# A change to a kernel

A Trainium2 kernel in Tile. Each change is traced through the code before it is run; then its result is given, and at the end why.

## The reference

~~~python
import jax
import jax.numpy as jnp
from jax import lax
import numpy as np
D_MODEL = 1024
BATCH = 1
SEQ = 2048
DEPTH = 1
CHUNK = 64
HEAD_DIM = 64
D_RWKV = 512
D_ATT = 512
D_MIX = D_RWKV + D_ATT
N_RWKV_HEADS = D_RWKV // HEAD_DIM
N_ATT_HEADS = D_ATT // HEAD_DIM
LORA_W = 64
LORA_A = 64
N_LEFT_CHUNKS = 8
BAND = (N_LEFT_CHUNKS + 1) * CHUNK
REL_CLIP = 128
N_REL = CHUNK + REL_CLIP
RMS_EPS = 1e-6
GN_EPS = 64e-5
D_SHIFT = 4 * D_RWKV + LORA_W + LORA_A
D_IN = D_SHIFT + 4 * D_ATT
kernel_name = 'hybrid_rwkv7_chunkattn_adaln_trunk'
def rms_norm(x, g):
    x32 = x.astype(jnp.float32)
    y = x32 * lax.rsqrt(jnp.mean(x32 * x32, axis=-1, keepdims=True) + RMS_EPS)
    return y.astype(x.dtype) * g
def token_shift(p, mu):
    prev = jnp.pad(p, ((0, 0), (1, 0), (0, 0)))[:, :-1]
    return p + mu * (prev - p)
def rwkv7_step(state, inp):
    r_t, w_t, k_t, v_t, a_t, b_t = inp
    sa = jnp.einsum('bhij,bhj->bhi', state, a_t)
    state = state * w_t[:, :, None, :] + sa[..., None] * b_t[:, :, None, :] + v_t[..., None] * k_t[:, :, None, :]
    y = jnp.einsum('bhij,bhj->bhi', state, r_t)
    return state, y
def rwkv7_mix(ps, w0, w2, a0, a2, k_k, k_a, r_k, lnx_g, lnx_b):
    b_, s_, _ = ps.shape
    f32 = jnp.float32
    r, k, v, g, wd, ad = jnp.split(ps, [D_RWKV, 2 * D_RWKV, 3 * D_RWKV, 4 * D_RWKV, 4 * D_RWKV + LORA_W], axis=-1)
    w_log = -jax.nn.softplus(-(w0 + jnp.tanh(wd) @ w2).astype(f32)) - 0.5
    decay = jnp.exp(-jnp.exp(w_log))
    a = jax.nn.sigmoid((a0 + ad @ a2).astype(f32))
    heads = lambda t: t.astype(f32).reshape(b_, s_, N_RWKV_HEADS, HEAD_DIM)
    r, k, v, decay, a = heads(r), heads(k), heads(v), heads(decay), heads(a)
    kk = k * k_k.astype(f32).reshape(N_RWKV_HEADS, HEAD_DIM)
    kk = kk / jnp.maximum(jnp.sqrt(jnp.sum(kk * kk, axis=-1, keepdims=True)), 1e-12)
    k = k * (1.0 + (a - 1.0) * k_a.astype(f32).reshape(N_RWKV_HEADS, HEAD_DIM))
    seq_first = lambda t: jnp.moveaxis(t, 1, 0)
    state0 = jnp.zeros((b_, N_RWKV_HEADS, HEAD_DIM, HEAD_DIM), f32)
    _, y = lax.scan(rwkv7_step, state0, (seq_first(r), seq_first(decay), seq_first(k), seq_first(v), seq_first(-kk), seq_first(kk * a)))
    y = jnp.moveaxis(y, 0, 1)
    mean = jnp.mean(y, axis=-1, keepdims=True)
    yc = y - mean
    y = yc * lax.rsqrt(jnp.mean(yc * yc, axis=-1, keepdims=True) + GN_EPS)
    y = y.reshape(b_, s_, D_RWKV) * lnx_g.astype(f32) + lnx_b.astype(f32)
    bonus = jnp.sum(r * k * r_k.astype(f32), axis=-1, keepdims=True) * v
    y = y + bonus.reshape(b_, s_, D_RWKV)
    return y.astype(ps.dtype), g
def chunk_band_attention(q, k, v, q_g, k_g, rel_bias):
    b_, s_, _ = q.shape
    nc = s_ // CHUNK
    pad = N_LEFT_CHUNKS * CHUNK
    def heads(t):
        return t.reshape(b_, s_, N_ATT_HEADS, HEAD_DIM).transpose(0, 2, 1, 3)
    q = heads(rms_norm(q.reshape(b_, s_, N_ATT_HEADS, HEAD_DIM), q_g).reshape(b_, s_, D_ATT))
    k = heads(rms_norm(k.reshape(b_, s_, N_ATT_HEADS, HEAD_DIM), k_g).reshape(b_, s_, D_ATT))
    v = heads(v)
    qc = q.reshape(b_, N_ATT_HEADS, nc, CHUNK, HEAD_DIM)
    def band(t):
        tp = jnp.pad(t, ((0, 0), (0, 0), (pad, 0), (0, 0))).reshape(b_, N_ATT_HEADS, nc + N_LEFT_CHUNKS, CHUNK, HEAD_DIM)
        return jnp.concatenate([tp[:, :, i:i + nc] for i in range(N_LEFT_CHUNKS + 1)], axis=3)
    kb, vb = band(k), band(v)
    s = jnp.einsum('bhnqd,bhnkd->bhnqk', qc, kb).astype(jnp.float32) * (HEAD_DIM ** -0.5)
    dist = jnp.arange(CHUNK)[:, None] + pad - jnp.arange(BAND)[None, :]
    rel_idx = jnp.clip(dist, -(CHUNK - 1), REL_CLIP) + (CHUNK - 1)
    bias = rel_bias[:, rel_idx].astype(jnp.float32)
    valid = (jnp.arange(nc)[:, None] * CHUNK + jnp.arange(BAND)[None, :] - pad) >= 0
    s = s + bias[None, :, None]
    s = jnp.where(valid[None, None, :, None, :], s, -1e30)
    p = jax.nn.softmax(s, axis=-1).astype(v.dtype)
    o = jnp.einsum('bhnqk,bhnkd->bhnqd', p, vb)
    return o.reshape(b_, N_ATT_HEADS, s_, HEAD_DIM).transpose(0, 2, 1, 3).reshape(b_, s_, D_ATT)
def setup_inputs(seed: int = 0) -> dict:
    key = jax.random.key(seed)
    ks = jax.random.split(key, 22)
    n = lambda i, shape: jax.random.normal(ks[i], shape, jnp.float32)
    L = DEPTH
    return {
        'x': n(0, (BATCH, SEQ, D_MODEL)),
        'c': n(1, (BATCH, D_MODEL)),
        'norm_g': 1.0 + 0.1 * n(2, (L, D_MODEL)),
        'w_ada': n(3, (L, D_MODEL, 3 * D_MODEL)) * (0.5 * D_MODEL ** -0.5),
        'b_ada': 0.02 * n(4, (L, 3 * D_MODEL)),
        'w_in': n(5, (L, D_MODEL, D_IN)) * (D_MODEL ** -0.5),
        'mu_shift': jax.random.uniform(ks[6], (L, D_SHIFT), jnp.float32),
        'w0': -1.0 + 0.5 * n(7, (L, D_RWKV)),
        'w2': n(8, (L, LORA_W, D_RWKV)) * (0.5 * LORA_W ** -0.5),
        'a0': 0.5 * n(9, (L, D_RWKV)),
        'a2': n(10, (L, LORA_A, D_RWKV)) * (0.5 * LORA_A ** -0.5),
        'k_k': 0.85 + 0.05 * n(11, (L, D_RWKV)),
        'k_a': 1.0 + 0.05 * n(12, (L, D_RWKV)),
        'r_k': 0.1 * n(13, (L, N_RWKV_HEADS, HEAD_DIM)),
        'lnx_g': 1.0 + 0.1 * n(14, (L, D_RWKV)),
        'lnx_b': 0.02 * n(15, (L, D_RWKV)),
        'q_norm_g': 1.0 + 0.1 * n(16, (L, HEAD_DIM)),
        'k_norm_g': 1.0 + 0.1 * n(17, (L, HEAD_DIM)),
        'rel_bias': 0.5 * n(18, (L, N_ATT_HEADS, N_REL)),
        'w_out': n(19, (L, D_MIX, D_MODEL)) * (D_MIX ** -0.5),
    }
def reference(x, c, norm_g, w_ada, b_ada, w_in, mu_shift, w0, w2, a0, a2, k_k, k_a, r_k, lnx_g, lnx_b, q_norm_g, k_norm_g, rel_bias, w_out):
    c_act = jax.nn.silu(c)
    for l in range(DEPTH):
        mod = c_act @ w_ada[l] + b_ada[l]
        shift, scale, gate = jnp.split(mod, 3, axis=-1)
        h = rms_norm(x, norm_g[l]) * (1.0 + scale[:, None, :]) + shift[:, None, :]
        proj = h @ w_in[l]
        ps = token_shift(proj[..., :D_SHIFT], mu_shift[l])
        pa = proj[..., D_SHIFT:]
        y_r, g_r = rwkv7_mix(ps, w0[l], w2[l], a0[l], a2[l], k_k[l], k_a[l], r_k[l], lnx_g[l], lnx_b[l])
        q, ka, va, g_a = jnp.split(pa, 4, axis=-1)
        y_a = chunk_band_attention(q, ka, va, q_norm_g[l], k_norm_g[l], rel_bias[l])
        y = jnp.concatenate([y_r * jax.nn.silu(g_r), y_a * jax.nn.silu(g_a)], axis=-1)
        x = x + gate[:, None, :] * (y @ w_out[l])
    return x
_drawn_inputs = setup_inputs
def setup_inputs(seed=0):
    import zlib
    import numpy as np
    out = dict(_drawn_inputs(seed))
    spreads = {}
    factors = {'b_ada': 4.614,
     'w2': 5.488,
     'k_k': 40.344,
     'k_a': 7.012,
     'lnx_g': 5.127,
     'lnx_b': 27.27,
     'q_norm_g': 8.0,
     'k_norm_g': 8.0,
     'rel_bias': 8.0}
    for name, (base, spread) in spreads.items():
        noise = np.random.default_rng([zlib.crc32(name.encode()), seed]).standard_normal(out[name].shape)
        drawn = base * np.exp(spread * noise) if base else spread * noise
        out[name] = jnp.asarray(drawn.astype(out[name].dtype))
    for name, factor in factors.items():
        out[name] = (out[name] * factor).astype(out[name].dtype)
    return out
~~~

## The kernel

This version passes the check below. Parts that the changes do not touch are left out, as marked.

~~~python
import math
from contextlib import ExitStack, nullcontext
import numpy as np
import concourse.bass as bass
import concourse.tile as tile
from concourse import mybir
F32 = mybir.dt.float32
F32R = mybir.dt.float32r
BF16 = mybir.dt.bfloat16
AF = mybir.ActivationFunctionType
ALU = mybir.AluOpType
AX = mybir.AxisListType
PSUM = bass.MemoryType.PSUM
DRAM = bass.MemoryType.DRAM
# ... lines 15 to 20 stand in the diff
NP = 4
TA = 512
TR = 256
NCB = TR // 64
C0 = math.exp(-0.5)
BIG = 1e30
SC = {}
_o = 0
for _n, _w in [("ng", 8), ("bada", 24), ("mu", 17), ("w0", 4), ("a0", 4), ("kk", 4), ("ka", 4),
               ("rk", 4), ("lg", 4), ("lb", 4), ("qg", 1), ("kg", 1), ("rbc", 8), ("c", 8)]:
    SC[_n] = (_o, _o + _w)
    _o += _w
NSC = _o
PN = 3
I0, I1 = 0.02, 0.3
HB = 2
# ... lines 37 to 47 stand in the diff
NCP = CS["ma"][0]
def consts():
    c = np.zeros((P, NCS), np.float32)
    a = lambda n: c[:, CS[n][0]:CS[n][1]]
    a("ident")[:] = np.eye(P)
    s = np.arange(P)[:, None] % 64
    t = np.arange(P)[None, :]
    a("mq")[:] = np.where(t < 64, s <= t, s < t - 64)
# ... lines 56 to 61 stand in the diff
    return c
def body(tc, nc, x, xT, wi, wadaT, wadaG, wo, sc, cst, bx, w2, a2, cb, eyes, outT):
    ctx = ExitStack()
    with ctx:
        pool = lambda name, st=ctx, **k: st.enter_context(tc.tile_pool(name=name, **k))
        cp = pool("cp", bufs=1)
        dp = pool("dp", bufs=1, space=DRAM)
        wx = pool("wx", bufs=2)
        psp = pool("psp", bufs=2, space=PSUM)
        y_d = dp.tile([NP, P, S], F32, name="y_d")
        ar_d = dp.tile([NP, P, 2 * S], F32, name="ar_d")
        kb_d = dp.tile([NP, P, 2 * S], F32, name="kb_d")
        bv_d = dp.tile([NP, P, S], F32, name="bv_d")
        v_d = dp.tile([NP, P, S], F32, name="v_d")
        sg_d = dp.tile([NP, P, S], F32, name="sg_d")
        sct = cp.tile([P, NSC], F32, name="sct")
        nc.sync.dma_start(out=sct, in_=sc)
        cs = cp.tile([P, NCP], F32, name="cs")
        nc.sync.dma_start(out=cs, in_=cst[:, 0:NCP])
        col = lambda n, i: sct[:, SC[n][0] + i:SC[n][0] + i + 1]
        cols = lambda n: sct[:, SC[n][0]:SC[n][1]]
        C = lambda n: cs[:, CS[n][0]:CS[n][1]]
        ident = C("ident")
# ... lines 85 to 90 left out
        nhalf = cp.tile([P, 16], F32, name="nhalf")
        nc.gpsimd.memset(nhalf, -0.5)
        one = cp.tile([P, 1], F32, name="one")
        nc.gpsimd.memset(one, 1.0)
        def sub(eng, out, full, hi):
            eng.tensor_tensor(out=out, in0=full, in1=hi.bitcast(F32), op=ALU.subtract)
        ld1 = [None]
        def split_half(src, q):
            return split(src[:, q * 512:(q + 1) * 512])
        def split(src):
            raw = wx.tile([P, 512], F32, name="raw", tag="raw", bufs=3)
            ld1[0] = nc.sync.dma_start(out=(raw if len(src.shape) == 2 else raw.rearrange("p (a b) -> p a b", b=src.shape[2])), in_=src)
            hi = wx.tile([P, 512], F32R, name="whi", tag="whi", bufs=3)
            nc.scalar.copy(out=hi, in_=raw)
            lo = wx.tile([P, 512], F32R, name="wlo", tag="wlo", bufs=3)
            sub(nc.gpsimd, lo, raw, hi)
            return hi, lo
        def gemm_k(ps, w, h, k, kw, first, last):
            (wh, wl), (hh, hl) = w, h
            f = slice(kw * P, kw * P + P)
            nc.tensor.matmul(ps, lhsT=wh[:, f], rhs=hh[:, k, :], start=first, stop=False)
            nc.tensor.matmul(ps, lhsT=wh[:, f], rhs=hl[:, k, :], start=False, stop=False)
            nc.tensor.matmul(ps, lhsT=wl[:, f], rhs=hh[:, k, :], start=False, stop=last)
        def gemm(ps, src, h):
            ws = [split_half(src, q) for q in range(2)]
            for k in range(KT):
                gemm_k(ps, ws[k // 4], h, k, k % 4, k == 0, k == KT - 1)
        modv = cp.tile([P, 24], F32, name="modv")
        wcall = cp.tile([P, NP, S // 64], F32, name="wcall")
        def mod_part(wp, sil, ms):
            for m in ms:
                w = wp.tile([P, D], F32, name="wada", bufs=7)
                nc.sync.dma_start(out=w, in_=wadaT[m])
                nc.vector.tensor_tensor_reduce(out=w, in0=w, in1=sil, scale=1.0, scalar=0.0, op0=ALU.mult, op1=ALU.add,
# ... lines 125 to 132 stand in the diff
    xa_d = dp.tile([KT, P, S], F32, name="xa_d")
    yr_d = dp.tile([NP, P, S], F32, name="yr_d")
    rq = pool("rq", e["ctx"], bufs=1, side="right", reuse_waits="tile")
    NB = S // TR
    l_d = dp.tile([NB, NCB * 2 * 8, 32, 32], F32, name="l_d")
    xt_d = dp.tile([NB, NCB * 2 * 8, 32, 32], F32, name="xt_d")
    blk_st = {}
    late = [None]
    def home(b, first):
        return late[0] if b % 3 == 2 else first
    def load2(name, src, b):
        o = home(b, ra).tile([P, NP, NCB, 2, 64], F32, name=f"{name}{b % 3}", bufs=1)
        nc.sync.dma_start(out=o.rearrange("p k a b c -> p k (a b c)"),
                          in_=src[:, :, 2 * b * TR:2 * (b + 1) * TR].rearrange("k p t -> p k t"))
        return o
    def diag(b, q, blk):
        o = 64 - 64 * q + 32 * blk
        g = blk_st[b]["g"].rearrange("p c (k q) t -> p q (c k) t", q=2)
        return g[o:o + 32, q, :, 64 + 32 * blk:96 + 32 * blk]
    def dview(d, b, q, blk):
        return d[b].rearrange("(k q h) s t -> k q s h t", k=2, q=2)[blk, q]
    def prefetch(b):
        blk_st[b] = dict(ar=load2("ar", ar_d, b), kb=load2("kb", kb_d, b))
    def qchunk(b, c, psa):
        s_ = blk_st[b]
        ar, kb = s_["ar"], s_["kb"]
        if c == 0:
            s_["g"] = home(b, rq).tile([P, NCB, 8, P], F32, name=f"g{b % 3}", bufs=1)
        g = s_["g"]
        pqs = [psa("ps_q").rearrange("p (a b) -> p a b", b=P) for _ in range(2)]
        with tc.manual_schedule(engines=PE_ONLY):
            for i in range(4):
                for q in range(2):
                    hr = slice(64 * q, 64 * q + 64)
                    nc.tensor.matmul(pqs[q][:, i, :], lhsT=kb[hr, i, c, :, :].rearrange("p a b -> p (a b)"),
                                     rhs=ar[hr, i, c, :, :], start=(i == 0), stop=(i == 3))
        for q in range(2):
            nc.vector.tensor_tensor(out=g[:, c, q::2, :], in0=pqs[q], in1=C("mq").unsqueeze(1).broadcast_to([P, 4, P]), op=ALU.mult)
        if c == NCB - 1:
            for blk in range(2):
                for q in range(2):
                    nc.sync.dma_start(out=dview(l_d, b, q, blk), in_=diag(b, q, blk))
    def qmat(b, psa):
        prefetch(b)
        for c in range(NCB):
            qchunk(b, c, psa)
            yield
    def inv(b):
        lt = rq.tile([P, 32, 32], F32, name="lt", bufs=1)
        xt = rq.tile([P, 16, 32], F32, name="xtt", bufs=1)
        nc.sync.dma_start(out=xt.rearrange("p a b -> p (a b)"), in_=eyes)
# ... lines 184 to 189 stand in the diff
            nc.vector.tensor_tensor(out=pv_, in0=xt[:, 0:nj, s].unsqueeze(2).broadcast_to([P, nj, nt]),
                                    in1=lt[:, s, s + 1:32].unsqueeze(1).broadcast_to([P, nj, nt]), op=ALU.mult)
            nc.vector.tensor_tensor(out=xt[:, 0:nj, s + 1:32], in0=xt[:, 0:nj, s + 1:32], in1=pv_, op=ALU.add)
            yield
        for q in range(2):
            nc.sync.dma_start(out=xt_d[b, :, q::2, :], in_=xt[64 * q:64 * q + 64])
# ... lines 196 to 225 stand in the diff
def run(*items):
    N = 60
    done = [0] * len(items)
    for i in range(1, N + 1):
        for j, (g, n, f0, f1) in enumerate(items):
            want = int(n * min(1.0, max(0.0, (i / N - f0) / (f1 - f0))) + 1e-6)
            while done[j] < want:
                next(g, None)
                done[j] += 1
def drain(g):
    for _ in g:
        pass
def phase_a(tc, nc, e):
    x, xT, wi, bx, cst, cb, wadaG, w2, a2 = (e[k] for k in ("x", "xT", "wi", "bx", "cst", "cb", "wadaG", "w2", "a2"))
    C, col, cols, ident, derived = (e[k] for k in ("C", "col", "cols", "ident", "derived"))
    g1, modv, wcall, nhalf, psp, wx, pool, one = (e[k] for k in ("g1", "modv", "wcall", "nhalf", "psp", "wx", "pool", "one"))
    y_d, ar_d, kb_d, bv_d, v_d, sg_d = (e[k] for k in ("y_d", "ar_d", "kb_d", "bv_d", "v_d", "sg_d"))
    gemm, gemm_k, split, mod_part, sub, ld1 = (e[k] for k in ("gemm", "gemm_k", "split", "mod_part", "sub", "ld1"))
    st = ExitStack()
    with st:
        ap = pool("ap", st, bufs=1)
        ps_t = pool("ps_t", st, bufs=3, space=PSUM)
# ... lines 248 to 256 left out
        def TT(o, i0, i1, eng=nc.vector):
            eng.tensor_tensor(out=o, in0=i0, in1=i1, op=ALU.mult)
        def TS(eng, o, i, a, b):
            eng.tensor_scalar(out=o, in0=i, scalar1=a, scalar2=b, op0=ALU.mult, op1=ALU.add)
# ... lines 261 to 266 left out
        def load_x(b):
            ss = ap.tile([P, 8], F32, name="ss", bufs=2)
            for i in range(8):
                xt = ap.tile([P, 512], F32, name="xt", tag="xt", bufs=2)
# ... lines 271 to 275 left out
        def load_x0():
# ... lines 277 to 286 left out
            ps = pst("ps_ss")
# ... lines 288 to 338 left out
        first = [psp.tile([P, 512], F32, name=f"ps_first{i}", tag="pj") for i in range(2)] + [pst("ps_first2"), pst("ps_first3")]
# ... lines 340 to 371 left out
        for src in (w2, a2):
# ... lines 373 to 376 left out
            hi, lo = (ap.tile([P, 512], F32R, name=f"lw{len(lws)}{i}") for i in range(2))
# ... lines 378 to 383 left out
        bones = ap.tile([P, P], F32R, name="bonesr")
# ... lines 385 to 391 left out
        ma, mb = mab[:, 0:384], mab[:, 384:640]
# ... lines 393 to 397 left out
                nc.tensor.matmul(sm[o, j:j + 2], lhsT=sq[:, i * 64:(i + 1) * 64], rhs=C("bo2"), start=True, stop=True)
# ... lines 399 to 401 left out
        def proj(b, p, h, hold):
# ... lines 403 to 409 left out
            def gm(j):
                if b + p == 0:
                    return first[j]
                ps = psp.tile([P, 512], F32, name="ps_qkvg", tag="pj")
                gemm(ps, wi[17 + 4 * j + p], h)
                return ps
            for j in range(2):
                ps = gm(j)
# ... lines 418 to 426 left out
            ps = gm(2)
# ... lines 428 to 430 left out
            rq = ap.tile([P, 16], F32, name="rq", bufs=2)
# ... lines 432 to 475 left out
        def attn(b, p, hold):
# ... lines 477 to 488 left out
            for u in range(2):
# ... lines 490 to 493 left out
                for hh_ in range(2):
                    for v in range(2):
# ... lines 496 to 516 left out
                        for lo in range(0, nk, 3):
                            hi = min(nk, lo + 3)
# ... lines 519 to 538 left out
                for h2 in range(2):
                    hr = slice(64 * h2, 64 * h2 + 64)
# ... lines 541 to 547 left out
        def shift(b, ft, h, out):
            ps = psp.tile([P, 512], F32, name="ps_r", tag="pj")
# ... lines 550 to 558 left out
        def rproj(b, p, h):
            tsl = slice(b * TA, b * TA + TA)
            tsl2 = slice(2 * b * TA, 2 * b * TA + 2 * TA)
            if p == 0:
                lo = W("lora")
# ... lines 564 to 566 left out
                for q in range(2):
                    hr = slice(64 * q, 64 * q + 64)
                    hi = lor[0][q][0:64]
# ... lines 570 to 597 left out
            nc.vector.tensor_tensor_scan(sig, C("scan"), sig, 0.0, ALU.mult, ALU.add)
# ... lines 599 to 622 left out
            for q in range(2):
                hr = slice(64 * q, 64 * q + 64)
# ... lines 625 to 635 left out
            pb = psm("ps_b")
            for i in range(2):
                nc.tensor.matmul(pb, lhsT=bones, rhs=rks[i], start=(i == 0), stop=(i == 1))
            bv = r1
# ... lines 640 to 645 left out
        def gate():
# ... lines 647 to 650 left out
            for hf in range(2):
                acc = W("gacc")
                for k in range(KT):
                    w = wx.tile([P, 512], F32, name="raw", tag="raw", bufs=3)
# ... lines 655 to 659 left out
                    if k % 2 == 1:
                        yield
                ps = pst("ps_gate")
                for m in range(4):
                    nc.tensor.matmul(ps[:, m:m + 1], lhsT=acc[:, m * P:(m + 1) * P], rhs=one, start=True, stop=True)
                o = 16 + 4 * hf
                nc.vector.tensor_tensor(out=modv[:, o:o + 4], in0=ps[:, 0:4], in1=cols("bada")[:, o:o + 4], op=ALU.add)
                yield
        nblk = S // TA
        std = [(f"p{p} r{p}", "-1" if p == 0 else str(p - 1)) for p in range(NP)]
        prev = None
        for b in range(nblk):
            h = h0 if b == 0 else build_h(b, rb_next)
            holds = [[] for _ in range(NP)]
            jobs = {f"p{p}": (proj(b, p, h, holds[p]), 4) for p in range(NP)}
            jobs.update({f"r{p}": (rproj(b, p, h), 9) for p in range(NP)})
            att = {str(p): attn(b, p, holds[p]) for p in range(NP)}
            att["-1"] = prev
            for u, (gj, aj) in enumerate(std if b + 1 < nblk else LAST):
                if b + 1 == nblk and aj == "3":
                    kst.close()
                    ra = pool("ra", e["ctx"], bufs=1, side="right", reuse_waits="tile")
                if u == 1 and b + 1 < nblk:
                    with (tc.issue_after(ld1[0].ins) if b == 0 else nullcontext()):
                        rb_next = load_x(b + 1)
                gj = [jobs[n] for n in gj.split()]
                aj = [att[n] for n in aj.split() if att[n] is not None]
                g, a = seq(*(t[0] for t in gj)), seq(*aj)
                gt = gate() if (b, u) == GU else iter(())
                run((g, sum(t[1] for t in gj) + EX, 0, 1), (a, 8 * len(aj), F0, F1), (gt, 10, G0, G1))
                drain(gt)
                drain(a)
                drain(g)
            prev = att[str(NP - 1)]
            if b + 1 < nblk:
                for _ in range(NPRE):
                    next(prev)
        late = [jobs[n] for n in LATE.split()]
        ast.close()
# ... lines 699 to 713 stand in the diff
    st = ExitStack()
    with st:
        rp = pool("rp", st, bufs=1, reuse_waits="tile")
        q_["late"][0] = rp
        ps_m = pool("ps_mr", st, bufs=2, space=PSUM, reuse_waits="tile")
# ... lines 719 to 729 stand in the diff
            b, c = divmod(n, NCB)
            s_ = blk_st[b]
            return s_["ar"][:, :, c], s_["kb"][:, :, c], s_["g"][:, c]
        def state_keys(n):
            kb = of(n)[1]
            pk = psm("ps_kt")
            for p in range(NP):
                nc.tensor.transpose(pk[:, p * P:(p + 1) * P], kb[:, p].rearrange("p a b -> p (a b)"), ident)
# ... lines 738 to 765 stand in the diff
                a = 64 - 64 * q
                nc.scalar.copy(out=t1s[n][a + 32:a + 64], in_=pms[q][a + 32:a + 64])
        def merge2(n):
            g = of(n)[2]
            pms = [psm(f"ps_mh{q}")[:, 0:128].rearrange("p (a b) -> p a b", b=32) for q in range(2)]
            for i in range(4):
                for q in range(2):
                    a = 64 - 64 * q
                    nc.tensor.matmul(pms[q][a:a + 32, i, :], lhsT=t1s[n][a + 32:a + 64, i, :], rhs=g[a + 32:a + 64, 2 * i + q, 96:128],
                                     start=(i == 0), stop=(i == 3))
            for q in range(2):
                a = 64 - 64 * q
                nc.scalar.copy(out=g[a:a + 32, q::2, 96:128], in_=pms[q][a:a + 32])
        def from_values(n):
            g = of(n)[2]
            pys[n] = [ps_y.tile([P, NP, 64], F32, name=f"ps_py{q}", tag=f"y{q}") for q in range(2)]
            for i in range(NP):
                for q, (hr, ho) in enumerate(HALVES):
# ... lines 784 to 795 stand in the diff
            pus = [ps_u.tile([P, NP, 64], F32, name=f"ps_u{q}", tag="u") for q in range(2)]
# ... lines 797 to 813 stand in the diff
            yr = slice(64 * (n % 2), 64 * (n % 2) + 64)
            for i in range(NP):
                for q, (hr, _) in enumerate(HALVES):
                    nc.tensor.matmul(pys[n][q][hr, i, :], lhsT=ar[hr, i, 0, :], rhs=z[hr, i, :], start=(i == 0), stop=False)
            for i in range(NP):
                for q, (hr, _) in enumerate(HALVES):
                    nc.tensor.matmul(pys[n][q][hr, i, :], lhsT=g[:, 2 * i + q, 0:64], rhs=uvs[n][:, 2 * i + q, :],
# ... lines 821 to 943 stand in the diff
    fm = lambda v: v.reshape(-1, P).T
    x = f["x"][0]
    wt = lambda w: w.reshape(KT, P, -1, P).transpose(2, 1, 0, 3).reshape(-1, P, D)
    rb = f["rel_bias"][0]
    dup = lambda v: np.concatenate([v, v])[:, None]
    parts = {
        "ng": fm(f["norm_g"][0]), "bada": fm(f["b_ada"][0]), "mu": fm(f["mu_shift"][0]), "w0": fm(f["w0"][0]),
        "a0": fm(f["a0"][0]), "kk": fm(f["k_k"][0]), "ka": fm(f["k_a"][0]), "rk": fm(f["r_k"][0].reshape(-1)),
        "lg": fm(f["lnx_g"][0]), "lb": fm(f["lnx_b"][0]), "qg": dup(f["q_norm_g"][0]), "kg": dup(f["k_norm_g"][0]),
        "c": fm(f["c"][0]), "rbc": np.broadcast_to(rb[:, 191], (P, 8)),
    }
    dist = 128 + np.arange(P)[:, None] - np.arange(256)[None, :]
    idx = np.clip(dist, -63, 128) + 63
    return {
        "x": x.reshape(16, P, D), "xT": x.T.reshape(KT, P, S), "wi": wt(f["w_in"][0]), "wadaT": f["w_ada"][0].T.reshape(24, P, D)[:16], "wadaG": f["w_ada"][0][:, 2 * D:].reshape(KT, P, D),
        "wo": wt(f["w_out"][0]), "sc": np.concatenate([parts[n] for n in SC], axis=1), "cst": consts(),
        "cb": np.broadcast_to(f["c"][0], (P, D)), "bx": rb[:, idx].transpose(1, 0, 2), "w2": f["w2"][0], "a2": f["a2"][0],
        "eyes": np.repeat(np.eye(32, dtype=np.float32).reshape(16, 2, 32).transpose(1, 0, 2).reshape(2, 512), 64, axis=0),
    }
def kernel(**inputs):
    import concourse.bacc as bacc
    from concourse.bass_utils import run_bass_kernel_spmd as run
    nc = bacc.Bacc("TRN2", target_bir_lowering=False, num_devices=1)
    arrays, args = {}, {}
    for n, v in layout(inputs).items():
        v = np.ascontiguousarray(v)
        arrays["in_" + n] = v
        args[n] = nc.dram_tensor("in_" + n, v.shape, mybir.dt.from_np(v.dtype), kind="ExternalInput").ap()
    args["outT"] = nc.dram_tensor("out_0", _OUT, F32, kind="ExternalOutput").ap()
    with tile.TileContext(nc, **TCARGS) as tc:
        body(tc, nc, **args)
    r = run(nc, [arrays], core_ids=[0])
    o = np.asarray(r.results[0]["out_0"])
    return np.ascontiguousarray(o.reshape(D, S).T).reshape(1, S, D)
~~~

## The check

Each version is built for the chip and then run in the instruction-level simulator with its race detector on. The run must end, and the outputs must be finite and agree with the reference within bounds. A version can fail by a data race, a semaphore race, a deadlock, NaN or inf, wrong values, a read of memory that it has not written, or a refusal by the build. The simulator fills memory that was never written with NaN and refuses most reads of bytes that still belong to an earlier tile. Tile gives a tile its slot at its first write; tiles of one tag take their slots in the order in which the code first writes them, while other ready work may be reordered; a deadlock over slots is found when the kernel is built.

## Change 1, to the kernel above

~~~diff
--- before.py
+++ after.py
@@ -15,6 +15,7 @@
 P = 128
 TCARGS = dict(schedule_with_timeline_sim=True)
 PE_ONLY = {mybir.EngineType.PE}
+PINNED = {mybir.EngineType.PE, mybir.EngineType.DVE, mybir.EngineType.Activation}
 S = 2048
 D = 1024
 KT = D // P
@@ -37,11 +38,10 @@
 EX = 0
 LAST, LATE = [("p0 r0", "-1"), ("p1 r1", "0"), ("p2", "1"), ("p3 r2", "2"), ("", "3")], "r3"
 G0, G1, GU, A0 = 0, 1, (1, 3), 0
-N0, FS = 26, [24] * 7 + [60]
 F0, F1, NPRE = 0.01, 0.97, 1
 CS = {}
 _o = 0
-for _n, _w in [("ident", 128), ("mq", 128), ("bo2", 2), ("scan", TA), ("ma", 384), ("mb", 256), ("bones", 128)]:
+for _n, _w in [("ident", 128), ("mq", 128), ("bo2", 2), ("scan", TA), ("ma", 384), ("mb", 256), ("bones", 128), ("cen", 128)]:
     CS[_n] = (_o, _o + _w)
     _o += _w
 NCS = _o
@@ -56,6 +56,7 @@
     blk = (np.arange(P)[:, None] // 64 == np.arange(P)[None, :] // 64)
     a("bones")[:] = blk
     a("bo2")[:] = blk[:, ::64]
+    a("cen")[:] = np.eye(P) - blk / 64.0
     a("ma")[64:, 0:64] = BIG
     a("mb")[:64, 192:] = BIG
     a("scan")[:] = (np.arange(TA) % 64 != 0)
@@ -125,8 +126,8 @@
                                                accum_out=modv[:, m:m + 1])
                 nc.vector.tensor_tensor(out=modv[:, m:m + 1], in0=modv[:, m:m + 1], in1=col("bada", m), op=ALU.add)
         g1 = derived(8)
-        q, att0 = phase_a(tc, nc, locals())
-        phase_r(tc, nc, locals(), q, att0)
+        q = phase_a(tc, nc, locals())
+        phase_r(tc, nc, locals(), q)
 def q_setup(tc, nc, e, ra):
     eyes, pool, dp, C, ar_d, kb_d, y_d = (e[k] for k in ("eyes", "pool", "dp", "C", "ar_d", "kb_d", "y_d"))
     wo, xT, outT, psp, modv, split_half, gemm_k, sub = (e[k] for k in ("wo", "xT", "outT", "psp", "modv", "split_half", "gemm_k", "sub"))
@@ -184,6 +185,7 @@
         for q in range(2):
             nc.sync.dma_start(out=lt[64 * q:64 * q + 64], in_=l_d[b])
         pd = rq.tile([P, 512], F32, name="pd", bufs=1)
+        yield
         for s in range(31):
             nj, nt = s // 2 + 1, 31 - s
             pv_ = pd[:, 0:nj * nt].rearrange("p (a b) -> p a b", b=nt)
@@ -196,30 +198,29 @@
         for blk in range(2):
             for q in range(2):
                 nc.sync.dma_start(out=diag(b, q, blk), in_=dview(xt_d, b, q, blk))
-    def output(b, half, t0=0, n=512):
-        tsl = slice(b * 512 + t0, b * 512 + t0 + n)
-        src, dst, y = (xT, xa_d, y_d) if half else (xa_d, outT, yr_d)
+    def output(b, half):
+        tsl = slice(b * 512, b * 512 + 512)
         yh, yl = [], []
         for k in range(4):
-            r = rq.tile([P, 512], F32, name="yraw", bufs=2)[:, 0:n]
-            nc.sync.dma_start(out=r, in_=y[k, :, tsl])
-            yh.append(ra.tile([P, 512], F32R, name=f"yh{k}", bufs=1)[:, 0:n])
+            r = rq.tile([P, 512], F32, name="yraw", bufs=4)
+            nc.sync.dma_start(out=r, in_=y_d[k, :, tsl])
+            yh.append(ra.tile([P, 512], F32R, name=f"yh{k}", bufs=1))
             nc.scalar.copy(out=yh[k], in_=r)
-            yl.append(ra.tile([P, 512], F32R, name=f"yl{k}", bufs=1)[:, 0:n])
+            yl.append(ra.tile([P, 512], F32R, name=f"yl{k}", bufs=1))
             sub(nc.gpsimd, yl[k], r, yh[k])
         for m in range(KT):
             w = split_half(wo[m], half)
-            xt = rq.tile([P, 512], F32, name="xres", bufs=3)[:, 0:n]
-            nc.sync.dma_start(out=xt, in_=src[m, :, tsl])
-            ps = psp.tile([P, 512], F32, name="ps_out", tag="pj")[:, 0:n]
+            xt = rq.tile([P, 512], F32, name="xres", bufs=3)
+            nc.sync.dma_start(out=xt, in_=xT[m, :, tsl])
+            ps = psp.tile([P, 512], F32, name="ps_out", tag="pj")
             for k in range(4):
                 gemm_k(ps, w, (yh[k].unsqueeze(1), yl[k].unsqueeze(1)), 0, k, k == 0, k == 3)
                 if k < 3:
                     yield
             nc.vector.scalar_tensor_tensor(out=xt, in0=ps, scalar=modv[:, 16 + m:17 + m], in1=xt, op0=ALU.mult, op1=ALU.add)
-            nc.gpsimd.dma_start(out=dst[m, :, tsl], in_=xt)
-            yield
-    return dict(xa_d=xa_d, yr_d=yr_d, ra=ra, prefetch=prefetch, st=blk_st, qchunk=qchunk, qmat=qmat, inv=inv, output=output, late=late)
+            nc.gpsimd.dma_start(out=xa_d[m, :, tsl], in_=xt)
+            yield
+    return dict(xa_d=xa_d, yr_d=yr_d, y_d=y_d, rq=rq, ra=ra, prefetch=prefetch, st=blk_st, qchunk=qchunk, qmat=qmat, inv=inv, output=output, late=late)
 def seq(*gs):
     for g in gs:
         yield from g
@@ -699,15 +700,16 @@
         q = q_setup(tc, nc, e, ra)
         att0 = q["output"](0, 1)
         gs = seq(*(t[0] for t in late)), seq(q["qmat"](0, pst), q["inv"](0), q["qmat"](1, pst))
-        run((gs[0], 9 * len(late), 0, 1), (gs[1], 40, 0, 1), (att0, N0, A0, 1))
+        run((gs[0], 9 * len(late), 0, 1), (gs[1], 41, 0, 1), (att0, 32, A0, 1))
         for g in gs:
             drain(g)
-        return q, att0
-def phase_r(tc, nc, e, q_, att0):
+        drain(att0)
+        return q
+def phase_r(tc, nc, e, q_):
     C, col, ident = (e[k] for k in ("C", "col", "ident"))
-    nhalf, pool, wcall = (e[k] for k in ("nhalf", "pool", "wcall"))
-    bv_d, v_d, sg_d, wo, outT, wx, psp, modv = (e[k] for k in ("bv_d", "v_d", "sg_d", "wo", "outT", "wx", "psp", "modv"))
-    xa_d, yr_d, ra, blk_st, output = (q_[k] for k in ("xa_d", "yr_d", "ra", "st", "output"))
+    nhalf, pool, wcall, sub, gemm_k = (e[k] for k in ("nhalf", "pool", "wcall", "sub", "gemm_k"))
+    bv_d, v_d, sg_d, wo, xT, cst, outT, wx, psp, modv = (e[k] for k in ("bv_d", "v_d", "sg_d", "wo", "xT", "cst", "outT", "wx", "psp", "modv"))
+    xa_d, yr_d, y_d, rq, ra, blk_st = (q_[k] for k in ("xa_d", "yr_d", "y_d", "rq", "ra", "st"))
     NB, NCH = S // TR, S // 64
     LO, HI = slice(0, 64), slice(64, 128)
     HALVES = ((LO, HI), (HI, LO))
@@ -719,11 +721,10 @@
         ps_y = pool("ps_y", st, bufs=1, space=PSUM, reuse_waits="tile")
         ps_u = pool("ps_u", st, bufs=2, space=PSUM, reuse_waits="tile")
         psm = lambda name: ps_m.tile([P, 512], F32, name=name, tag="m")
-        pinned = lambda: tc.manual_schedule(engines=PE_ONLY)
         bc = lambda t: t.unsqueeze(2).broadcast_to([P, 8, 64])
-        kts, uvs, x1s, t1s, pys, pairs, last = {}, {}, {}, {}, {}, {}, []
+        kts, uvs, x1s, t1s, pys, vfs, sides, fins = {}, {}, {}, {}, {}, {}, {}, []
         def load_pair(name, src, m):
-            o = rp.tile([P, NP, P], F32, name=name, bufs=2)
+            o = rp.tile([P, NP, P], F32, name=name, bufs=1)
             nc.sync.dma_start(out=o, in_=src[:, :, m * P:(m + 1) * P].rearrange("k p t -> p k t"))
             return o
         def of(n):
@@ -738,28 +739,29 @@
             kts[n] = rp.tile([P, 8, 64], F32, name="kt", bufs=2)
             nc.scalar.copy(out=kts[n].rearrange("p a b -> p (a b)"), in_=pk)
         def values(n):
-            vf = pairs[n // 2][0]
+            vf = vfs.pop(n // 2)
             pv = psm("ps_vr")
             for p in range(NP):
-                nc.tensor.transpose(pv[:, p * P:(p + 1) * P], vf[:, p], ident)
+                nc.tensor.matmul(pv[:, p * P:(p + 1) * P], lhsT=vf[:, p], rhs=cen, start=(p == 0), stop=(p == NP - 1))
             pv = pv.rearrange("p (a b) -> p a b", b=64)
             for d in range(2):
-                uvs[n + d] = rp.tile([P, 8, 64], F32, name="uv", bufs=4)
+                uvs[n + d] = rp.tile([P, 8, 64], F32, name="uv", bufs=3)
                 for q, (hr, _) in enumerate(HALVES):
                     nc.scalar.copy(out=uvs[n + d][hr, q::2, :], in_=pv[64 * d:64 * d + 64, q::2, :])
-        def turn(n):
-            g = of(n)[2]
-            x1s[n] = rp.tile([P, 4, 32], F32, name="x1", bufs=1)
+        def turn(b):
+            g = blk_st[b]["g"]
+            x1s[b] = rp.tile([P, NCB, 4, 32], F32, name="x1", bufs=1)
             for q in range(2):
                 a = 64 - 64 * q
-                nc.vector.transpose(out=x1s[n][a:a + 32], in_=g[a:a + 32, q::2, 64:96])
+                nc.vector.transpose(out=x1s[b][a:a + 32], in_=g[a:a + 32, :, q::2, 64:96])
         def merge1(n):
             g = of(n)[2]
+            x1 = x1s[n // NCB][:, n % NCB]
             pms = [psm(f"ps_mg{q}")[:, 0:128].rearrange("p (a b) -> p a b", b=32) for q in range(2)]
             for i in range(4):
                 for q in range(2):
                     a = 64 - 64 * q
-                    nc.tensor.matmul(pms[q][a + 32:a + 64, i, :], lhsT=g[a:a + 32, 2 * i + q, 96:128], rhs=x1s[n][a:a + 32, i, :],
+                    nc.tensor.matmul(pms[q][a + 32:a + 64, i, :], lhsT=g[a:a + 32, 2 * i + q, 96:128], rhs=x1[a:a + 32, i, :],
                                      start=(i == 0), stop=(i == 3))
             t1s[n] = rp.tile([P, 4, 32], F32, name="mg", bufs=1)
             for q in range(2):
@@ -784,12 +786,12 @@
                     nc.tensor.matmul(pys[n][q][ho, i, :], lhsT=g[hr, 2 * i + q, 64:128], rhs=uvs[n][hr, 2 * i + q, :], start=(i == 0), stop=False)
         def from_state(n, z):
             ar = of(n)[0]
-            pb = rp.tile([P, 4, 64], F32, name="pb", bufs=2)
+            pb = rp.tile([P, 4, 64], F32, name="pb", bufs=1)
             for i in range(NP):
                 for q, (hr, ho) in enumerate(HALVES):
                     nc.tensor.matmul(pys[n][q][ho, i, :], lhsT=ar[hr, i, 1, :], rhs=z[hr, i, :], start=False, stop=(i == 3))
-            nc.scalar.copy(out=pb[HI], in_=pys[n][0][HI])
-            nc.vector.tensor_copy(out=pb[LO], in_=pys[n][1][LO])
+            for q, (hr, ho) in enumerate(HALVES):
+                nc.scalar.copy(out=pb[ho], in_=pys[n][q][ho])
             return pb
         def solve(n, pb):
             g = of(n)[2]
@@ -797,17 +799,16 @@
             for i in range(NP):
                 for q, (hr, ho) in enumerate(HALVES):
                     nc.tensor.matmul(pus[q][ho, i, :], lhsT=g[ho, 2 * i + q, 64:128], rhs=pb[ho, i, :], start=(i == 0), stop=(i == 3))
-            nc.scalar.copy(out=uvs[n][HI, 0::2, :], in_=pus[0][HI])
-            nc.vector.tensor_copy(out=uvs[n][LO, 1::2, :], in_=pus[1][LO])
+            for q, (hr, ho) in enumerate(HALVES):
+                nc.scalar.copy(out=uvs[n][ho, q::2, :], in_=pus[q][ho])
         def state(n, z):
             pz = ps_u.tile([P, NP, 64], F32, name="ps_z", tag="u")
             for i in range(NP):
                 for q, (hr, _) in enumerate(HALVES):
                     nc.tensor.matmul(pz[hr, i, :], lhsT=kts[n][:, 2 * i + q, :], rhs=uvs[n][:, 2 * i + q, :], start=(i == 0), stop=(i == 3))
-            za = rp.tile([P, NP, 64], F32, name="za", bufs=1)
-            nc.vector.tensor_tensor(out=za, in0=pz, in1=z, op=ALU.add)
             zn = rp.tile([P, NP, 64], F32, name="z", tag="z", bufs=2)
-            nc.vector.tensor_tensor(out=zn, in0=za, in1=wcall[:, :, n].unsqueeze(2).broadcast_to([P, NP, 64]), op=ALU.mult)
+            nc.vector.tensor_tensor(out=zn, in0=pz, in1=z, op=ALU.add)
+            nc.vector.tensor_tensor(out=zn, in0=zn, in1=wcall[:, :, n].unsqueeze(2).broadcast_to([P, NP, 64]), op=ALU.mult)
             return zn
         def read_out(n, z, ys):
             ar, _, g = of(n)
@@ -821,123 +822,184 @@
                                      start=False, stop=(i == 3))
             for q, (hr, _) in enumerate(HALVES):
                 nc.scalar.copy(out=ys[yr, q::2, :], in_=pys[n][q][hr])
-        def gn1(ys):
-            s1 = rp.tile([P, 8], F32, name="s1", bufs=2)
-            nc.vector.tensor_reduce(out=s1, in_=ys, axis=AX.X, op=ALU.add)
-            nc.vector.tensor_scalar(out=s1, in0=s1, scalar1=-1.0 / 64, scalar2=None, op0=ALU.mult)
-            nc.gpsimd.tensor_tensor(out=ys, in0=ys, in1=bc(s1), op=ALU.add)
+        def square(ys):
             ysq = rp.tile([P, 8, 64], F32, name="ysq", bufs=1)
             nc.scalar.activation(ysq, ys, AF.Square)
+            return ysq
+        def spread(ysq):
             s2 = rp.tile([P, 8], F32, name="s2", bufs=2)
             nc.vector.tensor_reduce(out=s2, in_=ysq, axis=AX.X, op=ALU.add)
             nc.vector.tensor_scalar(out=s2, in0=s2, scalar1=1.0 / 64, scalar2=64e-5, op0=ALU.mult, op1=ALU.add)
             rs = rp.tile([P, 8], F32, name="rsg", bufs=2)
             nc.gpsimd.tensor_tensor(out=rs, in0=s2, in1=nhalf[:, 0:8], op=ALU.pow)
             return rs
-        def gn2(m, ys, rs):
-            _, gg, bv = pairs.pop(m)
+        def scaled(ys, rs):
             nc.vector.tensor_tensor(out=ys, in0=ys, in1=bc(rs), op=ALU.mult)
+        def flip(ys):
             pf = psm("ps_yf")
             for p in range(NP):
                 nc.tensor.transpose(pf[:, p * P:(p + 1) * P], ys[:, 2 * p:2 * p + 2, :].rearrange("p a b -> p (a b)"), ident)
             yf = rp.tile([P, NP, P], F32, name="yf", bufs=2)
             for p in range(NP):
                 nc.scalar.activation(yf[:, p, :], pf[:, p * P:(p + 1) * P], AF.Identity, scale=col("lg", p), bias=col("lb", p))
+            return yf
+        def gated(m, yf):
+            gg, bv = sides.pop(m)
             nc.vector.tensor_tensor(out=yf, in0=yf, in1=bv, op=ALU.add)
             nc.vector.scalar_tensor_tensor(out=yf, in0=yf, scalar=0.5, in1=gg, op0=ALU.mult, op1=ALU.mult)
-            if m >= NCH // 2 - 2:
-                last.append(yf)
+            j = m - (NCH // 2 - 2)
+            if j < 0:
+                nc.sync.dma_start(out=yr_d[:, :, m * P:(m + 1) * P].rearrange("k p t -> p k t"), in_=yf)
+                return
+            if j == 0:
+                fins.extend(rp.tile([P, NP, 2, P], F32R, name=f"fin{i}", tag=t, bufs=1) for i, t in enumerate(("ar2", "kb2")))
+            nc.scalar.copy(out=fins[0][:, :, j, :], in_=yf)
+            sub(nc.vector, fins[1][:, :, j, :], yf, fins[0][:, :, j, :])
+        def load_sides(m):
+            sides[m] = load_pair("gg", sg_d, m), load_pair("bv", bv_d, m)
+        wres = {}
+        def load_w(m, half):
+            raw = wx.tile([P, 512], F32, name="raw", tag="raw", bufs=3)
+            nc.sync.dma_start(out=raw, in_=wo[m, :, half * 512:half * 512 + 512])
+            if m < 3:
+                hi, lo = (wx.tile([P, 512], F32R, name=t, tag=t, bufs=3) for t in ("whi", "wlo"))
             else:
-                nc.sync.dma_start(out=yr_d[:, :, m * P:(m + 1) * P].rearrange("k p t -> p k t"), in_=yf)
-        def out_last(j):
-            tsl = slice(S - 256 + j * P, S - 128 + j * P)
-            xt = rp.tile([P, KT, P], F32, name="xlast", bufs=1)
-            nc.sync.dma_start(out=xt, in_=xa_d[:, :, tsl].rearrange("m p t -> p m t"))
-            for hf in range(2):
-                ps = psp.tile([P, 4, P], F32, name="ps_last", tag="pj")
-                for i in range(4):
-                    m = 4 * hf + i
-                    w = wx.tile([P, 512], F32, name="raw", tag="raw", bufs=3)
-                    nc.sync.dma_start(out=w, in_=wo[m, :, 0:512])
+                hi, lo = (rp.tile([P, 512], F32R, name=f"{t}{m}", bufs=1) for t in ("wrh", "wrl"))
+            nc.scalar.copy(out=hi, in_=raw)
+            sub(nc.vector, lo, raw, hi)
+            wres[m] = hi, lo
+        def fetch_y(job, k):
+            b, half, t0, n = job
+            r = rq.tile([P, 512], F32, name="yraw", bufs=4)[:, 0:n]
+            nc.sync.dma_start(out=r, in_=(y_d if half else yr_d)[k, :, b * 512 + t0:b * 512 + t0 + n])
+            return r
+        def split_y(r, k):
+            n = r.shape[1]
+            hi, lo = (ra.tile([P, 512], F32R, name=f"{t}{k}", bufs=1)[:, 0:n] for t in ("yh", "yl"))
+            nc.scalar.copy(out=hi, in_=r)
+            sub(nc.gpsimd, lo, r, hi)
+            return hi.unsqueeze(1), lo.unsqueeze(1)
+        def outputs(jobs, fin):
+            ys = None
+            late = None
+            for ji, job in enumerate(jobs):
+                b, half, t0, n = job
+                tsl = slice(b * 512 + t0, b * 512 + t0 + n)
+                src, dst = (xT, xa_d) if half else (xa_d, outT)
+                nxt = jobs[ji + 1] if ji + 1 < len(jobs) else None
+                if fin:
+                    ys = [tuple(f[:, k].rearrange("p a b -> p (a b)").unsqueeze(1) for f in fins) for k in range(4)]
+                elif ys is None:
+                    ys = [split_y(fetch_y(job, k), k) for k in range(4)]
+                ny, raws = [], []
+                for m in range(KT):
+                    xt = rq.tile([P, 512], F32, name="xres", bufs=3)[:, 0:n]
+                    nc.sync.dma_start(out=xt, in_=src[m, :, tsl])
+                    ps = psp.tile([P, 512], F32, name="ps_out", tag="pj")[:, 0:n]
+                    if m == 6 and nxt:
+                        raws = [fetch_y(nxt, k) for k in range(4)]
                     for k in range(4):
-                        nc.tensor.matmul(ps[:, i, :], lhsT=w[:, k * P:(k + 1) * P], rhs=last[j][:, k, :], start=(i + k == 0), stop=(i + k == 6))
-                    yield
-                for i in range(4):
-                    m = 4 * hf + i
-                    nc.vector.scalar_tensor_tensor(out=xt[:, m, :], in0=ps[:, i, :], scalar=modv[:, 16 + m:17 + m], in1=xt[:, m, :],
-                                                   op0=ALU.mult, op1=ALU.add)
-                nc.gpsimd.dma_start(out=outT[4 * hf:4 * hf + 4, :, tsl].rearrange("m p t -> p m t"), in_=xt[:, 4 * hf:4 * hf + 4, :])
-        fill = seq(att0, *(output(b, half) for b, half in ((1, 1), (2, 1), (0, 0), (3, 1), (1, 0), (2, 0))), output(3, 0, 0, 256))
+                        gemm_k(ps, wres[m], ys[k], 0, k, k == 0, k == 3)
+                        if m == KT - 1 and nxt:
+                            ny.append(split_y(raws[k], k))
+                        if k == 3 and half and nxt and nxt[1] == 0:
+                            load_w(m, 0)
+                        if k == 0 and late:
+                            late()
+                            late = None
+                        if k == 3:
+                            def late(xt=xt, ps=ps, m=m, dst=dst, tsl=tsl):
+                                nc.vector.scalar_tensor_tensor(out=xt, in0=ps, scalar=modv[:, 16 + m:17 + m], in1=xt, op0=ALU.mult, op1=ALU.add)
+                                nc.gpsimd.dma_start(out=dst[m, :, tsl], in_=xt)
+                        yield
+                ys = ny
+                if not nxt:
+                    late()
+                    late = None
+        jobs = [(b, 1, 0, 512) for b in (1, 2, 3)] + [(b, 0, 0, 512) for b in (0, 1, 2)] + [(3, 0, 0, 256)]
+        fill = outputs(jobs, False)
         work = dict(inv=iter(()), calls=0, done=0)
-        def gap(n=1):
-            for _ in range(n):
-                next(fill, None)
+        def gap():
+            next(fill, None)
             work["calls"] += 1
-            want = min(32, max(0, 32 * (work["calls"] - 4) // 14))
+            want = min(32, max(0, 2 * (work["calls"] - 4)))
             while work["done"] < want:
                 next(work["inv"], None)
                 work["done"] += 1
-        def begin(n):
-            state_keys(n)
-            turn(n)
-        with pinned():
+        cen = rp.tile([P, P], F32, name="cen", bufs=1)
+        nc.sync.dma_start(out=cen, in_=cst[:, CS["cen"][0]:CS["cen"][1]])
+        with tc.manual_schedule(engines=PINNED):
+            for m in range(KT):
+                load_w(m, 1)
             z = rp.tile([P, NP, 64], F32, name="z", tag="z", bufs=2)
             nc.gpsimd.memset(z, 0.0)
-            pairs[0] = [load_pair("vf", v_d, 0)]
+            vfs[0] = load_pair("vf", v_d, 0)
+            load_sides(0)
+            turn(0)
+            state_keys(0)
             values(0)
-            begin(0)
             merge1(0)
             gap()
             merge2(0)
             gap()
             from_values(0)
-            pend = ys = None
+            pend = None
             for n in range(NCH):
                 b, c = divmod(n, NCB)
+                even, more = n % 2 == 0, n + 1 < NCH
                 if c == 0:
                     if b + 2 < NB:
                         q_["prefetch"](b + 2)
                     work.update(inv=q_["inv"](b + 1) if b + 1 < NB else iter(()), calls=0, done=0)
-                more = n + 1 < NCH
+                    next(work["inv"], None)
                 pb = from_state(n, z)
                 gap()
                 if more:
-                    begin(n + 1)
+                    state_keys(n + 1)
+                solve(n, pb)
+                if even and more:
+                    vfs[n // 2 + 1] = load_pair("vf", v_d, n // 2 + 1) if n + 2 < NCH else None
+                if even and pend is not None:
+                    scaled(*pend[1:])
                 gap()
-                solve(n, pb)
+                gap()
+                yf = None
+                if even and pend is not None:
+                    yf = flip(pend[1])
+                elif not even and more:
+                    values(n + 1)
+                zn = state(n, z)
+                if even:
+                    ys = rp.tile([P, 8, 64], F32, name="ys", bufs=1)
+                read_out(n, z, ys)
+                z = zn
+                if not even:
+                    ysq = square(ys)
+                gap()
+                if yf is not None:
+                    gated(pend[0], yf)
+                    load_sides(n // 2)
                 gap()
                 if more:
+                    if c == NCB - 1:
+                        turn(b + 1)
                     merge1(n + 1)
-                if n % 2 == 0:
-                    pairs[n // 2] += [load_pair("gg", sg_d, n // 2), load_pair("bv", bv_d, n // 2)]
-                elif more:
-                    pairs[(n + 1) // 2] = [load_pair("vf", v_d, (n + 1) // 2)]
-                gap()
-                if n % 2 == 0 and pend is not None:
-                    gn2(*pend)
-                elif n % 2 == 1 and more:
-                    values(n + 1)
-                zn = state(n, z)
-                if n % 2 == 0:
-                    ys = rp.tile([P, 8, 64], F32, name="ys", bufs=2)
-                read_out(n, z, ys)
-                z = zn
                 gap()
                 if more:
                     merge2(n + 1)
-                if n % 2 == 1:
-                    pend = (n // 2, ys, gn1(ys))
-                gap()
+                if not even:
+                    pend = n // 2, ys, spread(ysq)
                 if b + 2 < NB:
                     q_["qchunk"](b + 2, c, psm)
                 if more:
                     from_values(n + 1)
-            for _ in range(20):
+            for _ in range(12):
                 next(fill, None)
-            gn2(*pend)
+            scaled(*pend[1:])
+            yf = flip(pend[1])
             drain(fill)
-            drain(out_last(0))
-            drain(out_last(1))
+            gated(pend[0], yf)
+            drain(outputs([(3, 0, 256, 256)], True))
 _OUT = (KT, P, S)
 def layout(a):
     f = {k: np.ascontiguousarray(np.asarray(v)) for k, v in a.items()}
~~~

### Trace

**1. Hunks in order.**
- Constants: `PINNED` is added, `N0, FS` go, and `cen` is appended to `CS` and filled with I - blk/64.
- `body`: `phase_a` returns only `q`.
- `inv`: an added first `yield`. `output` becomes half-1 only; `yraw` goes from 2 to 4 bufs.
- `phase_a` tail: counts 41 and 32, and `att0` is drained there.
- `phase_r`: bufs cut for `vf`, `gg`, `bv`, `uv`, `ys`, `pb`; `za` removed; `values` becomes a matmul; `turn` works per block.
- `gn1`/`gn2` are split. `fins` sit in tags `ar2`, `kb2`. Resident weights `wres`. `outputs` with a deferred `late`. Six gaps per chunk, with PE, DVE and Activation pinned.

**2. Is `cen` the same arithmetic as the removed mean subtraction?** `values` computes vf.T @ cen, so each head's 64 value columns lose their mean. State, u and y are linear in the value index, so y comes out centred; z starts at 0. The bonus comes from `bv_d`, which is untouched. `square`/`spread` then give the variance plus 64e-5. The values agree.
Flags: `start=(p == 0)` with M=128 clears all four quadrants of the bank. The Trainium skill's PSUM page says later matmuls without the flag overwrite where the bit is clear, so p=1..3 overwrite their own columns. `cen` is DMA-loaded before `values(0)`. `NCP = CS["ma"][0]` does not move. The loads of `mab` and `bones` are left out; the offsets of those constants do not move.

**3. Does `inv(b+1)` finish before its block is transposed?** `inv` takes 1 + 31 + 1 = 33 resumptions: one explicit at c == 0, then 32 from `want = 2*(calls-4)`, full at calls = 20. A chunk has six gaps: after `from_state`, two after `scaled`, after `square`, after `load_sides`, after `merge1`. Call 20 is chunk c=3's second gap; `turn(b + 1)` comes after that chunk's fifth gap, call 23. The final DMAs into `diag` therefore precede it. For block 0, `drain(g)` in `phase_a` finishes both. `l_d[b+1]` was filled by `qchunk(b+1, 3)` in block b-1, or by `qmat(1)`. Ordered.

**4. `x1`, bufs=1.** The last reader of `x1s[b]` is `merge1(4b+3)`, issued at chunk 4b+2; `turn(b+1)` is at 4b+3. The transpose operand has 32 partitions and free dims 4, 4, 32, in the same 32-partition bands as before. The bytes are g's finished diagonal blocks.

**5. `uv`, bufs=3.** `values(0)` takes A, B. At n=1, `values(2)` takes C, then A, since uvs[0] was last read in chunk 0. At n=3, `values(4)` takes B, then C, with uvs[3] in A still live. Each tile is written in four parts: LO even and HI odd by `values`, HI even and LO odd by `solve`. That covers all of it before `state`. No cycle forms.

**6. Other single buffers.** `vf` for pair 1 is loaded at n=0 after `values(0)` popped pair 0; at n=30 it is None and `values` is skipped at n=31. `sides[0]` is loaded up front; at n=2 `gated(0)` pops it and `load_sides(1)` follows; at n=30 `gated(14)`, then `load_sides(15)`. New `ys` is first written in `read_out` after `flip` of the old one. `pb` lives from `from_state` to `solve` of one chunk.

**7. Is `yr_d` read before it is written?** Segment s of `fill` has s-1 = 32·job + 4m + k; prefetch is at m=6, k=0. Pair m is gated in chunk 2m+2 after 2 + 6(2m+2) + 4 resumptions.
- Block 0: pair 3 after 54, fetched in 89.
- Block 1: pair 7 after 102, fetched in 121.
- Block 2: pair 11 after 150, fetched in 153.
- Half of block 3: pair 13 after 174, fetched in 185.
Block 2 has a margin of three segments, but every write is earlier in the code. Tile orders the rest.

**8. Resident weights.** `load_w(m, 1)` fills three `whi`/`wlo` slots for m=0..2 and own tags for m=3..7. Reload with half 0 happens only when `half and nxt and nxt[1] == 0`, which is job (3,1), at k == 3 just after the last `gemm_k` on that `wres[m]`. Columns half*512.. match `wo`'s k order. Job (0,0) finds all eight reloaded.

**9. `yh`/`yl`, bufs=1.** At m=7, `split_y(raws[k], k)` follows the last matmul using `ys[k]`. Four `yraw` tiles are live against four slots. The 256-wide job slices all of its operands to n.

**10. `late`.** Two `pj` tiles are live: m+1's first matmuls, then m's evacuation, so m+2 finds a free slot. `xres` has three slots with two live. The last m of a job is evacuated by the next job's k=0, or by `if not nxt: late()`. `xa_d` block 3 is written in jobs 2 and 3 and read in job 6.

**11. `fins`.** Tags `ar2`/`kb2` last served block 5 (chunks 20-23); block 7 uses residue 1. The first write is in chunk 30. 4·2·128·4 = 4096 bytes against the tag's 8192. j=0 and j=1 fill both halves before `outputs([(3, 0, 256, 256)], True)`. The dtype is F32R as produced by copy and subtract, so the operands are legal.

**12. Space, in bytes per partition.**
- wx: 9·2048 = 18432.
- rq: g0, g1 32768, lt 4096, xtt 2048, pd 2048, yraw 8192, xres 6144 = 55296.
- ra: 32768 + 16384 = 49152.
- rp: ar2, kb2, g2 32768; kt 4096; uv 6144; x1 2048; mg 512; pb 1024; z 2048; ys 2048; ysq 2048; s2, rsg 128; sides and vf 6144; yf 4096; wrh, wrl 20480; cen 512 = 84096.
- cp, visible: about 384 + 3104 + 64 + 32 + 96 + 512 = 4192.
The sum is 211168. The SBUF page gives about 208 KiB, 212992, so some 1.8 KB remain for the omitted derived columns. `phase_a` gains 4096 from `yraw`; its total cannot be formed because `ap` is partly left out.

**13. PSUM.** pj 2, m 2, y 2, u 2 make 8 banks. `solve` takes both u slots and `state` follows its copies. `from_values(n+1)` comes after `read_out(n)` has copied both y tiles.

**14. Pinning.** Every slot demand traced above is met by accessors issued earlier in code order, so fixed order on three engines forms no cycle. `qchunk` nests `PE_ONLY` inside `PINNED`; only matmuls are inside it. The Trainium skill does not say how nesting behaves.

**15. Weighing.** No fault was found. The riskiest access is the `yr_d` fetch for block 2, closed by `gated(pend[0], yf)` at chunk 24 standing before segment 153. The remaining risk is the narrow space total. The forecast is a pass.

Verdict before the run: it passes the check (chance of passing: 78 in 100).

### Result

The version passed the check. It also gave the right result on a Trainium2 chip.

## Why change 1 passed

A near version produced NaN or inf:

~~~text
NonfiniteError: yr_d_11926 has 16384 nan elements, 25%
~~~

From that version to this one:

~~~diff
--- before.py
+++ after.py
@@ -752,8 +752,7 @@
             g = blk_st[b]["g"]
             x1s[b] = rp.tile([P, NCB, 4, 32], F32, name="x1", bufs=1)
-            for c in range(NCB):
-              for q in range(2):
+            for q in range(2):
                 a = 64 - 64 * q
-                nc.vector.transpose(out=x1s[b][a:a + 32, c], in_=g[a:a + 32, c, q::2, 64:96])
+                nc.vector.transpose(out=x1s[b][a:a + 32], in_=g[a:a + 32, :, q::2, 64:96])
         def merge1(n):
             g = of(n)[2]
@@ -898,5 +897,5 @@
                     nc.sync.dma_start(out=xt, in_=src[m, :, tsl])
                     ps = psp.tile([P, 512], F32, name="ps_out", tag="pj")[:, 0:n]
-                    if m == 4 and nxt:
+                    if m == 6 and nxt:
                         raws = [fetch_y(nxt, k) for k in range(4)]
                     for k in range(4):
~~~

`fetch_y` must issue its `yr_d` read after `gated` has issued the write; Tile orders a read only behind writes that the code has already made. `outputs` fetches the next job's four tiles inside a filler segment, so the order rests on a count. Block 2 needs pairs 8 to 11. Pair 11 is gated in chunk 24, after 2 + 6·24 + 4 = 150 resumptions of `fill`. `if m == 6 and nxt:` puts the fetch in resumption 4·32 + 24 + 1 = 153, the first gap of chunk 25.

With `m == 4` the fetch falls in resumption 145, before pair 11's write. One `yr_d[k, :, 1024:1536]` read covers 128·512 = 65536 elements; the missing 128 columns are 16384 of them, exactly the message's 25%. The other fetches would survive `m == 4`: 81 against 54, 113 against 102, 177 against 174. So only block 2 breaks.

The rule comes from the code's order and from the check's statement that memory never written holds NaN. The message names `yr_d` but not the pair of accesses; the count and the share fix it. A chip run of the near version was not made; there the read would likely return whatever DRAM held.

The trace in hindsight. The forecast was right. Step 7 decided it: it found the block 2 fetch at resumption 153 against pair 11's write at 150, and step 15 named it the riskiest access. The result settles the doubts about space in step 12, whose total rested on left-out derived columns and on an unformed `phase_a` sum, and about nesting `PE_ONLY` inside `PINNED` in step 14, where the outcome was assumed.

To carry over. When a change prefetches a DRAM buffer from a generator interleaved with its producer, count resumptions for each block to the producer's last write and to the fetch, because Tile cannot order a read behind a write that the code makes later.
